# A change to a kernel

A Trainium2 kernel in Tile for eight cores. Each change is traced through the code before it is run; then its result is given, and at the end why.

## The inputs

From the reference program:

~~~python
D_MODEL = 1024
BATCH = 1
SEQ = 512
DEPTH = 1
MLA_HEADS = 8
MLA_Q_RANK = 384
MLA_KV_RANK = 256
MLA_NOPE = 64
MLA_ROPE = 32
MLA_V = 64
ROPE_BASE = 10000.0
DIFF_HEADS = 4
DIFF_D = 64
IN_SPLITS = (MLA_Q_RANK, MLA_KV_RANK, MLA_ROPE,
             2 * DIFF_HEADS * DIFF_D, 2 * DIFF_HEADS * DIFF_D, DIFF_HEADS * 2 * DIFF_D)
IN_WIDTH = sum(IN_SPLITS)
IN_OFFSETS = tuple(int(v) for v in np.cumsum(IN_SPLITS)[:-1])
REL_BUCKETS = 32
REL_MAX_DIST = 128
MEM_LEN = 256
MEM_HEADS = 4
MEM_HEAD_DIM = D_MODEL // MEM_HEADS
D_FF = 2816
Q_BLOCK = 128
ALPHA = (2.0 * DEPTH) ** 0.25
BETA = (8.0 * DEPTH) ** -0.25
LN_EPS = 1e-5
RMS_EPS = 1e-6
kernel_name = "hybrid_mla_diffattn_macaron_deepnorm"
~~~

The reference program's inputs, by name, type and shape, before any split over the cores:

~~~text
x: bfloat16 [1, 512, 1024]
mem: bfloat16 [1, 256, 1024]
rel_bias: bfloat16 [32, 8]
ffn1_w1: bfloat16 [1, 1024, 2816]
ffn1_w3: bfloat16 [1, 1024, 2816]
ffn1_w2: bfloat16 [1, 2816, 1024]
ln1_g: bfloat16 [1, 1024]
ln1_b: bfloat16 [1, 1024]
w_in: bfloat16 [1, 1024, 2208]
q_norm_g: bfloat16 [1, 384]
kv_norm_g: bfloat16 [1, 256]
w_q_b: bfloat16 [1, 384, 768]
w_kv_b: bfloat16 [1, 256, 1024]
lam_q1: bfloat16 [1, 64]
lam_k1: bfloat16 [1, 64]
lam_q2: bfloat16 [1, 64]
lam_k2: bfloat16 [1, 64]
diff_norm_g: bfloat16 [1, 128]
w_gate: bfloat16 [1, 1024, 2048]
b_gate: bfloat16 [1, 2048]
w_up_mla: bfloat16 [1, 512, 1024]
w_up_diff: bfloat16 [1, 512, 1024]
w_o: bfloat16 [1, 1024, 1024]
ln2_g: bfloat16 [1, 1024]
ln2_b: bfloat16 [1, 1024]
mem_w_q: bfloat16 [1, 1024, 1024]
mem_w_kv: bfloat16 [1, 1024, 2048]
mem_w_o: bfloat16 [1, 1024, 1024]
ln3_g: bfloat16 [1, 1024]
ln3_b: bfloat16 [1, 1024]
ffn2_w1: bfloat16 [1, 1024, 2816]
ffn2_w3: bfloat16 [1, 1024, 2816]
ffn2_w2: bfloat16 [1, 2816, 1024]
ln4_g: bfloat16 [1, 1024]
ln4_b: bfloat16 [1, 1024]
~~~

## The kernel

This version passes the check below. Parts that the changes do not touch are left out, as marked.

~~~python
import math
import numpy as np
import concourse.bass as bass
from concourse import mybir
from concourse.replica_groups import get_dma_mask_from_physical, logical_to_physical_core_id
BF = mybir.dt.bfloat16
F16 = mybir.dt.float16
F32 = mybir.dt.float32
ALU = mybir.AluOpType
ACTF = mybir.ActivationFunctionType
AX = mybir.AxisListType
GROUPS = [list(range(8))]
SHARD = ("core_a", "core_b", "hbm")
ALPHA = 2.0 ** 0.25
NEG = -1e30
def input_shard_spec():
    return {
        "rel_bias": (None, SHARD),
        "ffn1_w1": (None, None, SHARD),
        "ffn1_w3": (None, None, SHARD),
        "ffn1_w2": (None, SHARD, None),
        "ffn2_w1": (None, None, SHARD),
# ... lines 23 to 29 left out
def _bucket(n):
    n = np.maximum(n, 0)
    nf = np.maximum(n, 1).astype(np.float32)
    large = 16 + (np.log(nf / np.float32(16)) / np.float32(math.log(128 / 16)) * np.float32(16)).astype(np.int32)
    large = np.minimum(large, 31)
    return np.where(n < 16, n, large)
# ... lines 36 to 38 left out
    same = (p[:, None] % 64 == p[None, :] % 64).astype(np.float32)
# ... lines 40 to 60 left out
def kernel(tc, ins, outs):
# ... lines 62 to 71 left out
    def gate(dmas, after):
        for d in dmas:
            tc.add_manual_dep(d.ins, after.ins.name,
                              mybir.DependencyInfo(mybir.DependencyClass.Sync, mybir.DependencyReason.DATA), reason="prefetch window")
    with (
        tc.sbuf_pool(name="sb", bufs=1) as sb,
        tc.psum_pool(name="ps", bufs=1) as ps,
        tc.tile_pool(name="dr", bufs=1, space=bass.MemoryType.DRAM) as dr,
        tc.manual_schedule(),
    ):
        def st(name, shape, dt, tag=None):
            return sb.tile(shape, dt, name=name, tag=tag or name)
        def pt(name, shape, bank, dt=F32):
            return ps.tile(shape, dt, name=name, tag=f"bank{bank}")
        def kk(j):
            return j // 2 + 4 * (j % 2)
# ... lines 88 to 92 left out
        def ffn_tiles(pfx):
            w13 = st(pfx + "_w13", [128, 8, 2, 352], BF, tag="w13")
            w2 = st(pfx + "_w2", [128, 3, 1024], BF, tag="w2")
            vs = [ins[f"{pfx}_w{i}"][0].rearrange("(k p) f -> p k f", p=128) for i in (1, 3)]
            return w13, w2, vs, ins[pfx + "_w2"][0]
# ... lines 98 to 124 left out
        lamv = st("lamv", [128, 4, 64], BF)
        for i, nm in enumerate(("lam_q1", "lam_k1", "lam_q2", "lam_k2")):
            pool_e.dma_start(out=lamv[:, i, :], in_=ins[nm][0:1, :].broadcast_to([128, 64]))
        mems = st("mems", [128, 2, 1024], BF, tag="wA")
# ... lines 129 to 135 left out
        gdr = dr.tile([1, 640], BF, name="gdr")
        hank = st("hank", [128, 512], BF)
        g0 = gdr[:]
        def bias_table():
            for i in range(2):
                gps = pt(f"gps{i}", [1, 320], 6 + i)
                pe.matmul(gps[:], lhsT=relb[:], rhs=ohb[:, i * 320:(i + 1) * 320], start=True, stop=True)
                dve.tensor_copy(gsb[:, i * 320:(i + 1) * 320], gps[:])
            sp.dma_start(out=gdr[:], in_=gsb[:])
            base_loads()
# ... lines 146 to 156 left out
        def base_loads():
            sp.dma_start(out=xown[0:64, :], in_=x_rows[:, 0:512])
            sp.dma_start(out=xown[64:128, :], in_=x_rows[:, 512:1024])
            for k0 in range(0, 8, 2):
                sp.dma_start(out=winc[:, k0:k0 + 2, :], in_=win_v[:, k0:k0 + 2, 0:672])
            sp.dma_start(out=hank[:], in_=bass.AP(tensor=g0.tensor, offset=g0.offset, ap=[[1, 128], [1, 512]]))
            sp.dma_start(out=rkt[64:128, :], in_=c_rk[bass.ds(pid * 64, 64), :])
            sp.dma_start(out=part[:], in_=c_par[bass.ds(pid, 1), :, :].rearrange("o p t -> (o p) t"))
            sp.dma_start(out=wqk[:, :, 0:64], in_=win_v[:, :, bass.ds(pid * 64 + 672, 64)])
            sp.dma_start(out=wqk[:, :, 64:128], in_=win_v[:, :, bass.ds(pid * 64 + 1184, 64)])
        paced = []
        def bulk(out_ap, in_ap, after=None, pace=True):
            d = sp.dma_start(out=out_ap, in_=in_ap)
            if pace and len(paced) >= 3:
                gate([d], paced[-3])
            if after is not None:
                gate([d], after)
            paced.append(d)
        idb = st("idb", [128, 128], BF)
        dve.tensor_copy(idb[:], sqf[:, 0:128])
# ... lines 177 to 197 left out
        def x_chunk(k):
            tp = pt(f"xtp{k}", [128, 4, 128], 6 + k % 2, BF)
            for t in range(4):
                pe.transpose(tp[:, t, :], xs[:, t, k * 128:(k + 1) * 128], idb[:])
            src = tp[:].rearrange("p t c -> p (t c)")
            if k % 2 == 0:
                dve.tensor_copy(xT[:, k, :], src)
            else:
                act.copy(xT[:, k, :], src)
        LANDED = ((0, 0, 256), (1, 0, 128), (1, 128, 256))
        HB = ((4, 1), (0, 4), (5, 3))
        PIECES = ((0, 256), (256, 128), (384, 128))
        def receivers(nm):
            return [st(f"{nm}rcv{q}", [128, 8, w], BF, tag=f"rcv{q}") for q, (_, w) in enumerate(PIECES)]
        MS = ((0, 128), (128, 128), (256, 96))
        def tails(name, tag):
            t = st(name, [128, 8 * 192 + 256], BF, tag=tag)
            return t[:, 0:1536].rearrange("p (k c) -> p k c", k=8), t[:, 1536:1792]
        def pack(eng, tail, w13, k0):
            k = slice(k0, k0 + 2)
            for o, n, d in ((256, 64, 0), (320, 32, 128)):
                eng.tensor_copy(tail[:, k, d:d + 2 * n].rearrange("p k (i c) -> p k i c", i=2), w13[:, k, :, o:o + n])
        def ffn(rhs, w13, w2, nm, cc, sems, rcv, tail, tail_silu, before=None):
# ... lines 221 to 242 left out
            sl = st(nm + "sl", [128, 3, 512], BF, tag="sl")
            act.activation(sl[64:128, 2, :], hp[2][0][0:64, :], ACTF.Silu)
            rows = [slice(h * 64 + 32, h * 64 + 64) for h in range(2)]
            for h, r in enumerate(rows):
                act.activation(tail_silu[r, :], hp[2][1][h * 64:h * 64 + 32, :], ACTF.Silu)
            dve.tensor_tensor(out=aT[0:64, 2, :], in0=hp[2][0][64:128, :], in1=sl[64:128, 2, :], op=ALU.mult)
            for h, r in enumerate(rows):
                dve.tensor_tensor(out=aT[64:96, 2, h * 256:h * 256 + 256], in0=hp[2][1][r, :], in1=tail_silu[r, :], op=ALU.mult)
            for m in range(2):
                act.activation(sl[:, m, :], hp[m][0][:], ACTF.Silu)
                dve.tensor_tensor(out=aT[:, m, :], in0=hp[m][1][:], in1=sl[:, m, :], op=ALU.mult)
            if before is not None:
                before(8, 0)
            outs_ = []
            for q, (c0, w) in enumerate(PIECES):
                snd = st(f"{nm}snd{q}", [128, 8, w], BF, tag=f"snd{q}")
                per = min(512 // w, 4)
                for g in range(0, 8 // per, 2):
                    ops = [pt(f"{nm}o{q}{g + e}", [128, per, w], (6, 7, 0, 1)[g + e] if q == 0 else ((2, 3), (6, 7))[q - 1][e]) for e in range(2)]
                    for ms in ((0, 2), (1,)):
                        for e, op in enumerate(ops):
                            for s in range(per):
                                t0 = (per * (g + e) + s) * 64
                                for m in ms:
                                    n = MS[m][1]
                                    for h in range(2):
                                        pe.matmul(op[h * 64:(h + 1) * 64, s, :], lhsT=aT[0:n, m, t0:t0 + 64],
                                                  rhs=w2[0:n, m, h * 512 + c0:h * 512 + c0 + w],
                                                  start=m == 0 and s == 0, stop=m == 1, skip_group_check=True)
                    for e, op in enumerate(ops):
                        dst = snd[:, per * (g + e):per * (g + e + 1), :]
                        if e == 0:
                            act.activation(dst, op[:], ACTF.Copy, scale=0.5)
                        else:
                            evac = dve.tensor_scalar(out=dst, in0=op[:], scalar1=0.5, scalar2=None, op0=ALU.mult)
# ... lines 278 to 287 left out
        def keep_warm(n):
            if n:
                wps = pt(f"wps{warm_count[0]}", [128, 512], 0)
                warm_count[0] += 1
                for _ in range(n):
                    pe.matmul(wps[:], lhsT=idb[:], rhs=warm[:], start=True, stop=True)
        def norm(ys, nm, fill=(lambda: None, lambda: None), cols=((0, 0, 256), (1, 0, 256))):
# ... lines 295 to 297 left out
            pe.matmul(sp_[:], lhsT=avg, rhs=epsv[:, 0:2], start=True, stop=False, skip_group_check=True)
            for i, (q, c0, c1) in enumerate(cols):
                dve.bn_stats(out=bs[:, i, :], in_=ys[q][:, c0:c1])
            mv = st(nm + "mv", [128, 2], F32, tag="mv")
# ... lines 302 to 308 left out
            d2 = st(nm + "d2", [128, 1], F32, tag="d2")
            act.activation(d2[:], sp_[:, 0:1], ACTF.Square, bias=mv[:, 0:1], scale=-1.0)
            std = st(nm + "std", [128, 1], F32, tag="std")
            act.activation(std[:], sp_[:, 1:2], ACTF.Sqrt, bias=d2[:], scale=1.0)
            rstd = st(nm + "rstd", [128, 1], F32, tag="rstd")
            def finish():
                dve.reciprocal(out=rstd[:], in_=std[:])
            return mean, rstd, finish
        def table(func):
            wsil = st(f"tab{len(tabs)}", [128, 1], F32, tag="tab")
            tabs.append(0)
            act.activation(wsil[:], ones1[:], func)
        tabs = []
        ones1 = st("ones1", [128, 1], F32)
        pool_e.memset(ones1[:], 1.0)
        def ln_T(ys, nm, gi, bi, fill=None, **kw):
# ... lines 325 to 329 left out
            dve.tensor_scalar(out=xh[:, 0:256], in0=ys[0], scalar1=mean[:], scalar2=rstd[:], op0=ALU.subtract, op1=ALU.mult)
            act.activation(xh[:, 256:512], ys[1], ACTF.Identity, bias=nmr[:], scale=rstd[:])
            tps = [pt(nm + f"tp{i}", [128, n], bank, F16) for i, (n, bank) in enumerate(((256, 7), (128, 6), (64, 3), (64, 2)))]
            hT = st(nm + "hT", [128, 8, 64], F16)
            for b in range(3):
# ... lines 335 to 342 left out
            for j in (4, 7, 5, 6):
# ... lines 344 to 347 left out
                else:
                    op = act.activation(hT[:, j, :], src, ACTF.Identity, bias=o, scale=g)
            hT_ops.append(op)
            if nm != "l1":
                keep_warm(3)
            return hT
        hT_ops = []
        def residual(yt, hT, start=True):
            for q in range(2):
                for b in (2 * q, 2 * q + 1):
                    for a in range(2):
                        for h in range(2):
                            pe.matmul(yt[q][h * 64:(h + 1) * 64, (b % 2) * 128:(b % 2) * 128 + 128],
                                      lhsT=hT[:, 2 * b + h, :], rhs=alh[:, a, :],
                                      start=start and b % 2 == 0 and a == 0, stop=False, skip_group_check=True)
        def reduce8(yt, rcv, pieces=range(len(PIECES)), start=False):
            for q in pieces:
                c0, w = PIECES[q]
                for r in range(8):
                    pe.matmul(yt[c0 // 256][:, c0 % 256:c0 % 256 + w], lhsT=idb[:], rhs=rcv[q][:, r, :], start=start and r == 0 and c0 % 256 == 0, stop=r == 7, skip_group_check=True)
        gT = st("gT", [128, 56], F32)
        bgh = st("bgh", [128, 2], F32)
        dgs = st("dgs", [128, 1], F32)
        lt = st("lt", [128, 2, 64], F32)
        ls = st("ls", [128, 2], F32)
        def side():
            gtp = pt("gtp", [128, 56], 4, BF)
            pe.transpose(gtp[:], gvec[:], idb[0:56, 0:56])
            dve.tensor_copy(gT[:], gtp[:])
            dve.tensor_scalar(out=dgs[:], in0=gT[:, grow["diff_norm_g"]:grow["diff_norm_g"] + 1], scalar1=0.4, scalar2=None, op0=ALU.mult)
            dve.tensor_scalar(out=bgh[:], in0=gT[:, 54:56], scalar1=0.5, scalar2=None, op0=ALU.mult)
            dve.tensor_tensor(out=lt[:, 0, :], in0=lamv[:, 0, :], in1=lamv[:, 1, :], op=ALU.mult)
            dve.tensor_tensor(out=lt[:, 1, :], in0=lamv[:, 2, :], in1=lamv[:, 3, :], op=ALU.mult)
            dve.tensor_reduce(out=ls[:], in_=lt[:], op=ALU.add, axis=AX.X)
        def x_ahead(k, m):
            if (k, m) == (4, 0):
                bias_table()
            if k == 8:
                side()
                return
            if m == (0 if k < 4 else 2):
                for c in ((0, 1) if k == 0 else (k + 1, k + 2) if k in (1, 3, 5) else ()):
                    x_chunk(c)
            if (k, m) in ((0, 0), (2, 0), (3, 1), (4, 2)):
                pack(dve, w13ta, w13a, {0: 0, 2: 2, 3: 4, 4: 6}[k])
# ... lines 393 to 398 left out
        def hAj(j):
            return hA[j // 4][:, :, j % 4, :]
        def send_h(cc, dst, hT, sems):
            for i, (j0, d) in enumerate(dst):
                n = d.shape[2]
                inc = cc.remote_dma_broadcast_einops(d.rearrange("p r j t -> p r (j t)"),
                                                     hT[:, j0:j0 + n, :].rearrange("p j t -> p (j t)"),
                                                     remote_sem=sems[i], repeat="R p f -> S p R f")
                cc.wait_inc(sems[i], inc, acquire=[d])
        with tc.collective(replica_groups=GROUPS, shared_outs=[r[:] for r in rcv1] + [hAt[:], cA[:], kvA[:]], sems=7) as cc:
# ... lines 409 to 418 left out
            def mem_turn(bank, t, k0, n):
                tp = pt(f"mtp{bank}", [128, n, 128], bank, BF)
                for k in range(n):
                    pe.transpose(tp[:, k, :], mems[:, t, (k0 + k) * 128:(k0 + k + 1) * 128], idb[:])
                return mT[:, k0:k0 + n, t * 128:(t + 1) * 128], tp[:]
            mkv = st("mkv", [128, 512], F16)
            le = st("le", [128, 2], F32)
            table(ACTF.Sqrt)
            gate([sp.dma_start(out=wvd[:], in_=win_v[:, :, bass.ds((pid // 2) * 128 + 1696, 128)])], p_sent)
            gate([sp.dma_start(out=wqb[:], in_=ins["w_q_b"][0].rearrange("(k p) f -> p k f", p=128))], p_sent)
            gate([sp.dma_start(out=wkvb[:], in_=ins["w_kv_b"][0].rearrange("(k p) f -> p k f", p=128))], p_sent)
            gate([sp.dma_start(out=rqt[64:128, :], in_=c_rq[:, :])], p_sent)
            wgs = st("wgs", [128, 8, 256], BF)
            gate([sp.dma_start(out=wgs[:], in_=ins["w_gate"][0].rearrange("(k p) f -> p k f", p=128))], p_sent)
            wu = st("wu", [128, 8, 1024], BF, tag="wA")
            wu_v = [ins[nm][0].rearrange("(k p) f -> p k f", p=128) for nm in ("w_up_mla", "w_up_diff")]
            bulk(wu[:, 0, :], wu_v[0][:, 0, :], p_sent, False)
            sq_v = {nm: ins[nm][0].rearrange("(k p) f -> p k f", p=128) for nm in ("w_o", "mem_w_q", "mem_w_o")}
            reduce8(y1, rcv1, (0, 1))
            act.copy(*mem_turn(2, 1, 4, 4))
            reduce8(y1, rcv1, (2,))
            late = [mem_turn(1, 1, 0, 4), mem_turn(0, 0, 0, 8)]
            def mem_evac():
                act.copy(*late[0])
                dve.tensor_copy(*late[1])
            def mem_rest():
                mem_ps.append(mem_values())
            def mem_values():
                mvp = pt("mvp", [128, 2, 128], 1)
                for t in range(2):
                    for k in range(8):
                        pe.matmul(mvp[:, t, :], lhsT=mT[:, k, t * 128:(t + 1) * 128], rhs=wmv[:, k, :], start=k == 0, stop=k == 7)
                return mvp
            mkp_ = []
            def mem_keys(ks):
                if not mkp_:
                    mkp_.append(pt("mkp", [128, 256], 0))
                mkp = mkp_[0]
                for k in ks:
                    pe.matmul(mkp[:], lhsT=wmk[:, k, :], rhs=mT[:, k, :], start=k == 0, stop=k == 7)
            mem_ps = []
            h1T = ln_T(y1, "l1", grow["ln1_g"], grow["ln1_b"], (mem_evac, mem_rest), cols=LANDED)
            mem_keys(range(8))
            act.copy(mkv[:, 256:512], mem_ps[0][:].rearrange("p a b -> p (a b)"))
            act.copy(mkv[:, 0:256], mkp_[0][:])
            send_h(cc, ((0, hA[0]), (4, hA[1])), h1T, cc.sems[3:5])
            for k in (1, 2):
                bulk(wu[:, k, :], wu_v[0][:, k, :], hT_ops[-1], False)
            cpa = pt("cpa", [128, 384], 2)
            cpb = pt("cpb", [128, 384], 3)
            for j in range(8):
                pe.matmul(cpa[0:64, 0:384], lhsT=h1T[:, j, :], rhs=winc[:, kk(j), 0:384], start=j == 0, stop=j == 7)
                pe.matmul(cpb[64:128, 0:288], lhsT=h1T[:, j, :], rhs=winc[:, kk(j), 384:672], start=j == 0, stop=j == 7)
            wq = st("wq", [128, 3, 128], F16)
            wk = st("wk", [128, 2, 128], F16)
            for b in range(3):
                g = gT[:, grow["q_norm_g"] + b:grow["q_norm_g"] + b + 1]
                dve.tensor_scalar(out=wq[:, b, 0:96], in0=wqb[:, b, :], scalar1=g, scalar2=None, op0=ALU.mult)
                dve.tensor_scalar(out=wq[:, b, 96:112], in0=wqb[:, b, 80:96], scalar1=g, scalar2=None, op0=ALU.mult)
                dve.tensor_scalar(out=wq[:, b, 112:128], in0=wqb[:, b, 64:80], scalar1=g, scalar2=None, op0=ALU.mult)
            for b in range(2):
                g = gT[:, grow["kv_norm_g"] + b:grow["kv_norm_g"] + b + 1]
                dve.tensor_scalar(out=wk[:, b, :], in0=wkvb[:, b, :], scalar1=g, scalar2=None, op0=ALU.mult)
            wkm = st("wkm", [128, 2, 128], F16)
            for b in range(2):
                for i in range(2):
                    dve.tensor_scalar(out=wkm[:, b, i * 64:i * 64 + 64], in0=wk[:, b, 64:128], scalar1=part[:, i:i + 1], scalar2=None, op0=ALU.mult)
            scr = st("scr", [128, 384], BF)
            ss = st("ss", [128, 1], F32)
            act.activation(scr[64:128, 0:256], cpb[64:128, 0:256], ACTF.Square, scale=256 ** -0.5, accum_out=ss[64:128, :])
            act.activation(scr[0:64, :], cpa[0:64, :], ACTF.Square, scale=384 ** -0.5, accum_out=ss[0:64, :])
            cstd = st("cstd", [128, 1], F32)
            act.activation(cstd[:], ss[:], ACTF.Sqrt, bias=epsv[:, 2:3], scale=1.0)
            cn = st("cn", [128, 384], F16)
            dve.memset(cn[64:128, 256:320], 0.0)
            kr1 = st("kr1", [128, 32], F32)
            kr2 = st("kr2", [128, 32], F32)
            dve.tensor_tensor(out=kr1[64:128, :], in0=cpb[64:128, 256:288], in1=rkt[64:128, 0:32], op=ALU.mult)
            dve.tensor_tensor(out=kr2[64:128, 0:16], in0=cpb[64:128, 272:288], in1=rkt[64:128, 32:48], op=ALU.mult)
            dve.tensor_tensor(out=kr2[64:128, 16:32], in0=cpb[64:128, 256:272], in1=rkt[64:128, 48:64], op=ALU.mult)
            for i in range(2):
                pool_e.tensor_tensor(out=cn[64:128, 320 + 32 * i:352 + 32 * i], in0=kr1[64:128, :], in1=kr2[64:128, :], op=ALU.add)
            rc = st("rc", [128, 1], F32)
            dve.reciprocal(out=rc[:], in_=cstd[:])
            dve.tensor_scalar(out=cn[0:64, 0:384], in0=cpa[0:64, 0:384], scalar1=rc[0:64, :], scalar2=None, op0=ALU.mult)
            act.activation(cn[64:128, 0:256], cpb[64:128, 0:256], ACTF.Copy, scale=rc[64:128, :])
            act.activation(le[:], ls[:], ACTF.Exp)
            keep_warm(2)
            qps = pt("qps", [128, 512], 6)
            kps = pt("kps", [128, 512], 7)
            def diff_qk(js):
                for j in js:
                    pe.matmul(qps[0:64, :], lhsT=wqk[:, kk(j), 0:64], rhs=hAj(j), start=j == 0, stop=j == 7)
                    pe.matmul(kps[64:128, :], lhsT=wqk[:, kk(j), 64:128], rhs=hAj(j), start=j == 0, stop=j == 7)
            diff_qk(range(0, 5))
            ctp = pt("ctp", [128, 3, 128], 1, F16)
            for b in range(3):
                pe.transpose(ctp[:, b, :], cn[:, b * 128:(b + 1) * 128], idh[:])
            cT = st("cT", [128, 384], F16)
            c_sent = dve.tensor_copy(cT[:], ctp[:].rearrange("p a b -> p (a b)"))
            inc = cc.remote_dma_broadcast_einops(cA[:].rearrange("p r j t -> p r (j t)"), cT[:],
                                                 remote_sem=cc.sems[5], repeat="R p f -> S p R f")
            cc.wait_inc(cc.sems[5], inc, acquire=[cA[:]])
            inc = cc.remote_dma_broadcast_einops(kvA[:], mkv[:], remote_sem=cc.sems[6], repeat="R p f -> S p R f")
            cc.wait_inc(cc.sems[6], inc, acquire=[kvA[:]])
        nlam = st("nlam", [128, 1], F32)
        dve.scalar_tensor_tensor(out=nlam[:], in0=le[:, 1:2], scalar=-0.2, in1=le[:, 0:1], op0=ALU.add, op1=ALU.subtract)
        g4 = st("g4", [128, 2, 512], BF)
        for k in range(3, 8):
            bulk(wu[:, k, :], wu_v[k // 4][:, k % 4, :], c_sent)
        wo = st("wo", [128, 8, 1024], BF, tag="wg0")
        for k in range(5):
            bulk(wo[:, k, :], sq_v["w_o"][:, k, :])
        wmq = st("wmq", [128, 8, 1024], BF, tag="wg1")
        w13b, w2b, vs, v2 = ffn_tiles("ffn2")
        g_sent_ = []
        def load_ffn2():
            for k0 in range(0, 8, 2):
                for i in range(2):
                    bulk(w13b[:, k0:k0 + 2, i, :], vs[i][:, k0:k0 + 2, :], g_sent_[0], False)
        S_BANKS = (4, 5, 0)
        class Unit:
            def __init__(self, n_, nm, i, qT, kT, vv, extra, dst, obank):
                self.idx, self.nm, self.i, self.qT, self.kT, self.vv, self.extra, self.dst, self.obank = n_, nm + str(i), i, qT, kT, vv, extra, dst, obank
                self.n = (i + 1) * 128
            def scores(self):
                i, n = self.i, self.n
                self.s = pt(self.nm + "s", [128, 512], S_BANKS[self.idx % 3])
                pe.matmul(self.s[:, 0:n], lhsT=self.qT[:, i * 128:(i + 1) * 128], rhs=self.kT[:, 0:n], start=True, stop=False, skip_group_check=True)
                self.extra(self.s, i, n)
            def peak(self):
                n = self.n
                self.m = st(self.nm + "nm", [128, 1], F32, tag=f"nm{self.idx % 3}")
                dve.tensor_reduce(out=self.m[:], in_=self.s[:, 0:n], op=ALU.max, axis=AX.X, negate=True)
            def soft(self):
                n = self.n
                self.p = st(self.nm + "p", [128, 512], F16, tag=f"p{self.idx % 3}")
                self.l = st(self.nm + "l", [128, 1], F32, tag=f"l{self.idx % 3}")
                act.activation(self.p[:, 0:n], self.s[:, 0:n], ACTF.Exp, bias=self.m[:], scale=1.0, accum_out=self.l[:])
            def invert(self):
                self.rl = st(self.nm + "rl", [128, 1], F32, tag=f"rl{self.idx % 2}")
                dve.reciprocal(out=self.rl[:], in_=self.l[:])
            def rescale(self):
                self.invert()
                self.spread()
            def spread(self):
                self.dg = st(self.nm + "dg", [128, 128], F16, tag=f"dg{self.idx % 2}")
                dve.tensor_scalar(out=self.dg[:], in0=idh[:], scalar1=self.rl[:], scalar2=None, op0=ALU.mult)
            def turn(self):
                self.tp = pt(self.nm + "tp", [128, 512], 6 + self.idx % 2)
                for b in range(self.i + 1):
                    pe.matmul(self.tp[:, b * 128:(b + 1) * 128], lhsT=self.p[:, b * 128:(b + 1) * 128], rhs=self.dg[:], start=True, stop=True)
            def flip(self):
                self.pT = st(self.nm + "pT", [128, 512], F16, tag=f"pT{self.idx % 2}")
                if self.i == 2 and self.idx >= 4:
                    act.copy(self.pT[:, 0:self.n], self.tp[:, 0:self.n])
                else:
                    dve.tensor_copy(self.pT[:, 0:self.n], self.tp[:, 0:self.n])
            def out(self):
                i = self.i
                op = pt(self.nm + "o", [128, 128], self.obank)
                for b in range(i + 1):
                    pe.matmul(op[:], lhsT=self.vv[:, b, :], rhs=self.pT[:, b * 128:(b + 1) * 128], start=b == 0, stop=b == i)
                o_ops.append(act.copy(self.dst[:, 2 * i:2 * i + 2, :].rearrange("p s t -> p (s t)"), op[:]))
        o_ops = []
        diff_qk(range(5, 8))
        act.copy(dk[0:64, :], kps[64:128, :])
        for c in (slice(384, 512), slice(0, 384)):
            dve.tensor_scalar(out=dq[0:64, c], in0=qps[0:64, c], scalar1=0.125, scalar2=None, op0=ALU.mult)
        vps = pt("vps", [128, 4, 128], 1)
        def values(ts):
            for t in ts:
                for j in range(8):
                    for h in range(2):
                        pe.matmul(vps[h * 64:(h + 1) * 64, t, :], lhsT=hA[j // 4][:, 2 * t + h, j % 4, :], rhs=wvd[:, kk(j), :], start=j == 0, stop=j == 7)
        values((0, 1))
        vD = st("vD", [128, 4, 128], F16)
        oD = st("oD", [128, 8, 64], F16)
        rD = st("rD", [128, 8, 64], F16)
        oM = st("oM", [128, 8, 64], F16)
        rM = st("rM", [128, 8, 64], F16)
        mq = st("mq", [128, 512], F16)
        mk = st("mk", [128, 512], F16)
        vM = st("vM", [128, 4, 128], F16)
        def diff_bias(sp_, i, n):
            pe.matmul(sp_[:, 0:n], lhsT=jb, rhs=hank[:, 512 - n:512], start=False, stop=True, skip_group_check=True)
        def causal(sp_, i, n):
            pe.matmul(sp_[:, i * 128:n], lhsT=idb[:], rhs=mkb, start=False, stop=True, skip_group_check=True)
        def mla_qk():
            pool_e.tensor_copy(mk[64:128, :].rearrange("p (r t) -> p r t", r=8), cA[64:128, :, 5, :])
            U[0].rescale()
            U[0].turn()
            qp = [pt(f"qp{i}", [128, 512], (2, 7)[i]) for i in range(2)]
            for b in range(3):
                for i in range(2):
                    r = slice(64 * i, 64 * i + 64)
                    pe.matmul(qp[i][r, :], lhsT=wq[:, b, r], rhs=cA[:, :, 2 * b, :], start=b == 0, stop=b == 2)
            kp = pt("kp", [128, 512], 3)
            for b in range(2):
                pe.matmul(kp[:], lhsT=wk[:, b, :], rhs=cA[:, :, 2 * b + 1, :], start=b == 0, stop=b == 1)
            return qp, kp
        def mla_v():
            vmp = pt("vmp", [128, 4, 128], 1)
            for t in range(4):
                for b in range(2):
                    for h in range(2):
                        pe.matmul(vmp[h * 64:(h + 1) * 64, t, :], lhsT=cA[:, 2 * t + h, 2 * b + 1, :], rhs=wkm[:, b, :], start=b == 0, stop=b == 1)
            return vmp
        units = [Unit(e, "d", i, dq, dk, vD, diff_bias, oD, 3) for e, i in enumerate((3, 2, 1, 0))]
        units += [Unit(4 + e, "m", i, mq, mk, vM, causal, oM, (1, 2, 1, 2)[e]) for e, i in enumerate((3, 2, 1, 0))]
        od = st("od", [128, 4, 64], F32)
        hBt = st("hB", [128, 4096], F16, tag="winc")
        hB = {}
        for j0, n in HB:
            hB[j0] = hBt[:, j0 * 512:(j0 + n) * 512].rearrange("p (r j t) -> p r j t", r=8, j=n)
        def hBj(j):
            j0 = 0 if j < 4 else 4 if j == 4 else 5
            return hB[j0][:, :, j - j0, :]
        rcv2 = receivers("f2")
        rG = st("rG", [128, 2, 8, 64], F16)
        with tc.collective(replica_groups=GROUPS, shared_outs=[rD[:], rM[:], hBt[:], oA[:], rG[:]] + [r[:] for r in rcv2], sems=13) as cc:
            U = units
            N = len(U)
            for e in range(3):
                U[e].scores()
                if e < 2:
                    U[e].peak()
                    U[e].soft()
            values((2, 3))
            sG = st("sG", [128, 2, 8, 64], F16)
            gps_ = {}
            g_ops = []
            todo = [(g, j) for g in range(2) for j in range(8)]
            def gate_part(n):
                for _ in range(n):
                    g, j = todo.pop(0)
                    if j == 0:
                        gps_[g] = pt(f"gate{g}", [128, 512], 2 + g)
                    pe.matmul(gps_[g][:], lhsT=wgs[:, kk(j), g * 128:(g + 1) * 128], rhs=hAj(j), start=j == 0, stop=j == 7)
                    if j == 7:
                        g_ops.append(act.activation(sG[:, g], gps_[g][:].rearrange("p (r t) -> p r t", r=8), ACTF.Tanh, bias=bgh[:, g:g + 1], scale=0.5))
                    if j == 7 and g == 1:
                        send_gate(1)
            def send_gate(g):
                g_sem = cc.sems[(11, 9)[g]]
                inc = cc.remote_dma_broadcast_einops(rG[:, g], sG[:, g], remote_sem=g_sem, rearrange="R p S f -> S p R f")
                cc.wait_inc(g_sem, inc, acquire=[rG[:, g]])
            qp, kp = mla_qk()
            act.copy(vD[:], vps[:])
            for t in range(N + 1):
                if 0 < t < N - 1:
                    U[t].turn()
                if t + 2 < N:
                    U[t + 2].peak()
                    U[t + 2].soft()
                if t + 1 < N:
                    U[t + 1].invert()
                    if t == N - 2:
                        U[t].flip()
                    U[t + 1].spread()
                if t < N and t != N - 2:
                    U[t].flip()
                if t == 0:
                    dve.tensor_tensor(out=mq[64:128, :], in0=qp[1][64:128, :], in1=rqt[64:128, :], op=ALU.mult)
                    act.activation(mq[0:64, :], qp[0][0:64, :], ACTF.Copy, scale=96 ** -0.5)
                    act.copy(mk[0:64, :], kp[0:64, :])
                if t == 2:
                    act.copy(vM[:], vmp[:])
                if t == N:
                    dve.scalar_tensor_tensor(out=od[:], in0=rD[:, 1::2, :], scalar=nlam[:], in1=rD[:, 0::2, :], op0=ALU.mult, op1=ALU.add)
                if t in (6, 8):
                    gate_part(1)
                if t >= 1:
                    U[t - 1].out()
                if t == N - 2:
                    U[N - 1].turn()
                if t + 3 < N:
                    U[t + 3].scores()
                if t == 1:
                    vmp = mla_v()
                if 1 <= t <= 5:
                    gate_part(2)
                if t >= 1:
                    if t - 1 in (3, 7):
                        r, o, i = (rD, oD, 0) if t - 1 == 3 else (rM, oM, 1)
                        inc = cc.remote_dma_broadcast_einops(r[:], o[:], remote_sem=cc.sems[i], rearrange="R p S f -> S p R f")
                        cc.wait_inc(cc.sems[i], inc, acquire=[r[:]])
                        if i == 0:
                            send_gate(0)
            osq = st("osq", [128, 256], BF)
            act.activation(osq[:], od[:].rearrange("p a b -> p (a b)"), ACTF.Square)
            gate_part(3)
            oss = pt("oss", [128, 2], 0)
            for a in range(2):
                pe.matmul(oss[:, a:a + 1], lhsT=osq[:, a * 128:(a + 1) * 128], rhs=onesd[:, 0:1], start=True, stop=True)
            ors = st("ors", [128, 2], F32)
            ove = st("ove", [128, 2], F32)
            dve.tensor_scalar(out=ove[:], in0=oss[:], scalar1=1e-6, scalar2=None, op0=ALU.add)
            pool_e.tensor_tensor(out=ors[:], in0=ove[:], in1=half[:].broadcast_to([128, 2]), op=ALU.pow)
            gate_part(1)
            g_sent = g_ops[-1]
            g_sent_.append(g_sent)
            for k in (5, 6, 7):
                bulk(wo[:, k, :], sq_v["w_o"][:, k, :], o_ops[-1] if k < 7 else g_sent, False)
            wmo = st("wmo", [128, 8, 1024], BF, tag="wB")
            for w, nm in ((wmq, "mem_w_q"), (wmo, "mem_w_o")):
                for k in range(0, 8, 2):
                    bulk(w[:, k:k + 2, :], sq_v[nm][:, k:k + 2, :], g_sent, False)
            load_ffn2()
            y2 = [pt(f"y2{q}", [128, 256], 4 + q)[:] for q in range(2)]
            residual(y2, h1T)
            omp = st("omp", [128, 4, 64], F16)
            odg = st("odg", [128, 2, 128], F16)
            orb = [pt(f"orb{a}", [128, 128], 2 + a) for a in range(2)]
            odn = st("odn", [128, 4, 64], F16)
            dve.tensor_tensor(out=omp[:], in0=rM[:, 0::2, :], in1=rM[:, 1::2, :], op=ALU.add)
            def diff_norm():
                for a in range(2):
                    dve.tensor_scalar(out=odg[:, a, :], in0=idh[:], scalar1=ors[:, a:a + 1], scalar2=None, op0=ALU.mult)
                    pe.matmul(orb[a][:], lhsT=onesh[:], rhs=odg[:, a, :], start=True, stop=True)
                for a in range(2):
                    dve.scalar_tensor_tensor(out=odn[:, 2 * a:2 * a + 2, :].rearrange("p a b -> p (a b)"), in0=od[:, 2 * a:2 * a + 2, :].rearrange("p a b -> p (a b)"),
                                             scalar=dgs[:], in1=orb[a][:], op0=ALU.mult, op1=ALU.mult)
            def project(yt, zT, w, pairs):
                for j, q in pairs:
                    for h in range(2):
                        pe.matmul(yt[q][h * 64:(h + 1) * 64, :], lhsT=zT[:, j, :],
                                  rhs=w[:, j, h * 512 + q * 256:h * 512 + q * 256 + 256],
                                  start=False, stop=j == 7, skip_group_check=True)
            def up(i, src, q):
                yp = pt(f"up{i}{q}", [128, 4, 64], (6, 1, 7, 0)[2 * i + q])
                for b in range(4):
                    for m in range(q, 8, 2):
                        pe.matmul(yp[:, m // 2, :], lhsT=wu[:, 4 * i + b, m * 128:(m + 1) * 128], rhs=src[:, b, :],
                                  start=b == 0 and m == q, stop=b == 3, skip_group_check=True)
                return yp
            def gated(i, yps, z, q):
                dve.scalar_tensor_tensor(out=z[:, q::2, :], in0=rG[:, q, 4 * i:4 * i + 4, :],
                                         scalar=1.0, in1=yps[:], op0=ALU.add, op1=ALU.mult)
            z0, z = [st(nm, [128, 8, 64], F16) for nm in ("z0", "z1")]
            u0 = [up(0, omp, 0)]
            diff_norm()
            u0.append(up(0, omp, 1))
            u1 = [up(1, odn, q) for q in range(2)]
            for q in range(2):
                gated(0, u0[q], z0, q)
                gated(1, u1[q], z, q)
                s_ = slice(q, 8, 2)
                dve.tensor_tensor(out=z[:, s_, :], in0=z0[:, s_, :], in1=z[:, s_, :], op=ALU.add)
            project(y2, z, wo, [(j, q) for j in (0, 2, 4, 6) for q in range(2)] + [(j, q) for q in range(2) for j in (1, 3, 5, 7)])
            table(ACTF.Sqrt)
            h2T = ln_T(y2, "l2", grow["ln2_g"], grow["ln2_b"])
            table(ACTF.Exp)
            mqT = st("mqT", [128, 8, 64], F16)
            mqp = [pt(f"mqp{g}", [128, 4, 64], 2 + g) for g in range(2)]
            y3 = [pt(f"y3{q}", [128, 256], 4 + q)[:] for q in range(2)]
            mnm = st("mnm", [128, 2], F32)
            mp = st("mp", [128, 2, 256], F16)
            ml = st("ml", [128, 2], F32)
            mrl = st("mrl", [128, 2], F32)
            mpT = st("mpT", [128, 2, 2, 128], F16)
            moT = st("moT", [128, 8, 64], F16)
            dg = [st(f"mdg{a}", [128, 128], F16) for a in range(2)]
            rb = st("mrb", [128, 2, 128], F32, tag="hm")
            for g in range(2):
                for js in (range(0, 4), range(4, 8)):
                    for m in range(4 * g, 4 * g + 4):
                        for j in js:
                            pe.matmul(mqp[g][:, m % 4, :], lhsT=wmq[:, kk(j), m * 128:(m + 1) * 128], rhs=h2T[:, j, :],
                                      start=j == 0 and m % 4 == 0, stop=j == 7, skip_group_check=True)
                dve.tensor_scalar(out=mqT[:, 4 * g:4 * g + 4, :], in0=mqp[g][:], scalar1=1.0 / 16, scalar2=None, op0=ALU.mult)
            for a in range(2):
                msp = pt(f"msp{a}", [128, 256], (1, 0)[a])
                for c in range(2):
                    for h in range(2):
                        m = 2 * (2 * a + h) + c
                        pe.matmul(msp[h * 64:(h + 1) * 64, :], lhsT=mqT[:, m, :], rhs=kvA[:, m, 0:256], start=c == 0, stop=c == 1)
                dve.tensor_reduce(out=mnm[:, a:a + 1], in_=msp[:], op=ALU.max, axis=AX.X, negate=True)
                act.activation(mp[:, a, :], msp[:], ACTF.Exp, bias=mnm[:, a:a + 1], scale=1.0, accum_out=ml[:, a:a + 1])
            for a in range(2):
                mtp = pt(f"mtp_{a}", [128, 2, 128], 2 + a)
                for c in range(2):
                    pe.matmul(mtp[:, c, :], lhsT=mp[:, a, c * 128:(c + 1) * 128], rhs=idh[:], start=True, stop=True)
                act.copy(mpT[:, a, :, :], mtp[:])
                dve.reciprocal(out=mrl[:, a:a + 1], in_=ml[:, a:a + 1])
                dve.tensor_scalar(out=dg[a][:], in0=idh[:], scalar1=mrl[:, a:a + 1], scalar2=None, op0=ALU.mult)
                if a == 0:
                    residual(y3, h2T)
                mrp = pt(f"mrp{a}", [128, 128], (1, 0)[a])
                pe.matmul(mrp[:], lhsT=onesh[:], rhs=dg[a][:], start=True, stop=True)
                act.copy(rb[:, a, :], mrp[:])
            for a in range(2):
                mop = pt(f"mop{a}", [128, 4, 64], 6 + a)
                for m in range(4 * a, 4 * a + 4):
                    hd = m // 2
                    for c in range(2):
                        pe.matmul(mop[:, m % 4, :], lhsT=kvA[:, m, 256 + c * 128:256 + (c + 1) * 128],
                                  rhs=mpT[:, a, c, (hd % 2) * 64:(hd % 2) * 64 + 64], start=c == 0, stop=c == 1)
                dve.tensor_tensor(out=moT[:, 4 * a:4 * a + 4, :].rearrange("p (h c) t -> p h c t", c=2), in0=mop[:].rearrange("p (h c) t -> p h c t", c=2),
                                  in1=rb[:, a, :].rearrange("p (h o t) -> p h o t", h=2, o=1).broadcast_to([128, 2, 2, 64]), op=ALU.mult)
            project(y3, moT, wmo, [(j, q) for j in range(4) for q in range(2)] + [(j, q) for q in range(2) for j in range(4, 8)])
            table(ACTF.Sqrt)
            h3T = ln_T(y3, "l3", grow["ln3_g"], grow["ln3_b"])
            bulk(w2b[:, 0:2, :], v2[0:256, :].rearrange("(k p) d -> p k d", p=128), hT_ops[-1], False)
            bulk(w2b[0:96, 2, :], v2[256:352, :], hT_ops[-1], False)
            for i, nm in enumerate(("ln4_g", "ln4_b")):
                for h in range(2):
                    bulk(g4[h * 64:(h + 1) * 64, i, :], ins[nm][0:1, h * 512:(h + 1) * 512].broadcast_to([64, 512]), hT_ops[-1], False)
            table(ACTF.Silu)
            w13t, tl2 = tails("w13t", "wA")
            for k0 in (0, 2, 4):
                pack(pool_e, w13t, w13b, k0)
            send_h(cc, [(j0, hB[j0]) for j0, _ in HB], h3T, cc.sems[2:4] + cc.sems[10:11])
            pack(pool_e, w13t, w13b, 6)
            keep_warm(2)
            ffn(hBj, w13b, w2b, "f2", cc, cc.sems[4:7], rcv2, tail=w13t, tail_silu=tl2)
            table(ACTF.Sqrt)
            y4 = [pt("y40", [128, 256], 4)[:], pt("y41", [128, 128], 5)[:], pt("y42", [128, 128], 1)[:]]
            xo = st("xo", [128, 512], F32)
            xo3 = st("xo3", [128, 512], BF)
            def gather4(q, start):
                for r in range(8):
                    pe.matmul(y4[q], lhsT=idb[:], rhs=rcv2[q][:, r, :], start=start and r == 0, stop=r == 7, skip_group_check=True)
            gather4(0, True)
            gather4(1, True)
            for b in range(4):
                for a in range(2):
                    for h in range(2):
                        d = y4[max(b - 1, 0)][h * 64:(h + 1) * 64, (128 if b == 1 else 0):(256 if b == 1 else 128)]
                        pe.matmul(d, lhsT=h3T[:, 2 * b + h, :], rhs=alh[:, a, :], start=b == 3 and a == 0, stop=False, skip_group_check=True)
            gather4(2, False)
            mean, rstd, finish = norm(y4, "l4", cols=((0, 0, 256), (1, 0, 128), (2, 0, 128)))
            o_parts = []
            for i, (o, n) in enumerate(((0, 256), (256, 128), (384, 128))):
                s = slice(o, o + n)
                dve.scalar_tensor_tensor(out=xo[:, s], in0=y4[i], scalar=mean[:], in1=g4[:, 0, s], op0=ALU.subtract, op1=ALU.mult)
                if i == 0:
                    finish()
                dve.scalar_tensor_tensor(out=xo3[:, s], in0=xo[:, s], scalar=rstd[:], in1=g4[:, 1, s], op0=ALU.mult, op1=ALU.add)
                if i != 1:
                    o_parts.append((oA[:, i // 2], xo3[:, 128 * i:128 * i + 256], cc.sems[(7, 12, 8)[i]]))
            for arm in tc.SwitchCoreId([mybir.EngineType.Pool]):
                me = arm.logical % 8
                cores = [logical_to_physical_core_id(arm.logical - me + r, arm.node_id_4, trn_type="TRN2") for r in range(8)]
                masks = [get_dma_mask_from_physical(c, cores[0]) for c in cores]
                for dst, src, sem in o_parts if me else ():
                    cc.remote_dma(dst[:, me, :], src, remote_sem=sem, pid=cores[0] % 8, routing_id=arm.pa.rid, dma_engine_mask=masks[me])
                if me == 0:
                    for dst, src, sem in o_parts:
                        cc.wait_inc(sem, sum(bin(k).count("1") for k in masks[1:]), acquire=[dst])
        ov = out[0].rearrange("(r t) (h q c) -> h q t r c", r=8, h=2, q=2)
        for q, h, eng in ((0, 0, sp), (0, 1, sp), (1, 0, sp), (1, 1, act)):
            o = h * 512 + q * 256
            eng.dma_start(out=out[0, 0:64, o:o + 256], in_=xo3[h * 64:h * 64 + 64, q * 256:q * 256 + 256])
        for q in range(2):
            for h, eng in enumerate((sp, act)):
                eng.dma_start(out=ov[h, q][:, 1:8, :], in_=oA[h * 64:h * 64 + 64, q, 1:8, :])
~~~

## The check

Each version is built for the chip and then run in the instruction-level simulator with its race detector on. The run must end, and the outputs must be finite and agree with the reference within bounds. A version can fail by a data race, a semaphore race, a deadlock, NaN or inf, wrong values, a read of memory that it has not written, or a refusal by the build. The simulator fills memory that was never written with NaN and refuses most reads of bytes that still belong to an earlier tile. Tile gives a tile its slot at its first write; tiles of one tag take their slots in the order in which the code first writes them, while other ready work may be reordered; a deadlock over slots is found when the kernel is built.

## Change 1, to the kernel above

~~~diff
--- before.py
+++ after.py
@@ -656,9 +656,13 @@
                         gps_[g] = pt(f"gate{g}", [128, 512], 2 + g)
                     pe.matmul(gps_[g][:], lhsT=wgs[:, kk(j), g * 128:(g + 1) * 128], rhs=hAj(j), start=j == 0, stop=j == 7)
                     if j == 7:
+                        gates_done.append(g)
+            gates_done = []
+            def gate_out():
+                for g in gates_done:
                         g_ops.append(act.activation(sG[:, g], gps_[g][:].rearrange("p (r t) -> p r t", r=8), ACTF.Tanh, bias=bgh[:, g:g + 1], scale=0.5))
-                    if j == 7 and g == 1:
-                        send_gate(1)
+                        send_gate(g)
+                gates_done.clear()
             def send_gate(g):
                 g_sem = cc.sems[(11, 9)[g]]
                 inc = cc.remote_dma_broadcast_einops(rG[:, g], sG[:, g], remote_sem=g_sem, rearrange="R p S f -> S p R f")
@@ -696,17 +700,16 @@
                     U[t + 3].scores()
                 if t == 1:
                     vmp = mla_v()
-                if 1 <= t <= 5:
+                if 2 <= t <= 5:
                     gate_part(2)
                 if t >= 1:
                     if t - 1 in (3, 7):
                         r, o, i = (rD, oD, 0) if t - 1 == 3 else (rM, oM, 1)
                         inc = cc.remote_dma_broadcast_einops(r[:], o[:], remote_sem=cc.sems[i], rearrange="R p S f -> S p R f")
                         cc.wait_inc(cc.sems[i], inc, acquire=[r[:]])
-                        if i == 0:
-                            send_gate(0)
             osq = st("osq", [128, 256], BF)
             act.activation(osq[:], od[:].rearrange("p a b -> p (a b)"), ACTF.Square)
+            gate_out()
             gate_part(3)
             oss = pt("oss", [128, 2], 0)
             for a in range(2):
@@ -715,7 +718,8 @@
             ove = st("ove", [128, 2], F32)
             dve.tensor_scalar(out=ove[:], in0=oss[:], scalar1=1e-6, scalar2=None, op0=ALU.add)
             pool_e.tensor_tensor(out=ors[:], in0=ove[:], in1=half[:].broadcast_to([128, 2]), op=ALU.pow)
-            gate_part(1)
+            gate_part(3)
+            gate_out()
             g_sent = g_ops[-1]
             g_sent_.append(g_sent)
             for k in (5, 6, 7):
~~~

### Trace

1. Hunks in order.
   - Hunk 1: `gate_part` no longer issues the Tanh at `j == 7`; it appends `g` to `gates_done`. A new `gate_out()` issues the Tanh from `gps_[g]` into `sG[:, g]`, then `send_gate(g)`, for every listed gate. Touches PSUM tags bank2 (`gate0`) and bank3 (`gate1`), `sG`, `g_ops`, and semaphores 11 and 9.
   - Hunk 2: in the unit loop, `1 <= t <= 5` becomes `2 <= t <= 5`, and the `send_gate(0)` after the `rD` broadcast is removed. A `gate_out()` is added after the `osq` Square.
   - Hunk 3: the final `gate_part(1)` becomes `gate_part(3)`, followed by a second `gate_out()`, before `g_sent = g_ops[-1]`.

2. Does the number of parts still come to 16? `todo` holds 2 x 8 = 16 pairs. The old count is 5 x 2 at t = 1..5, 1 at t = 6, 1 at t = 8, then 3 and 1, which is 16. The new count is 4 x 2 at t = 2..5, which is 8, then 1 + 1, then 3 + 3, which is 16. No `pop` on an empty list occurs, and no chain is left open.

3. Do the new names exist when they are used? `gates_done = []` follows the definition of `gate_part` but precedes its first call at t = 2. `send_gate` is defined before the first `gate_out()` call. The first `gate_out()` sees [0], because gate 0 ends at t = 5. The second sees [1], because gate 1's `j = 7` is the last pop. Each gate is therefore evaluated and sent once, and `g_ops[-1]` is gate 1's Tanh, as `g_sent` needs.

4. Do the semaphores still pair? `send_gate(0)` uses `cc.sems[11]` and `send_gate(1)` uses `cc.sems[9]`, once each, each followed by its own `wait_inc` with `acquire=[rG[:, g]]`. The only reads of `rG` are in `gated`, which comes later. Moving the gate 0 send later puts it before the `rG` reads still, so no wait is lost by the removed `send_gate(0)`.

5. Now the lifetime of the PSUM tiles. `gps_[g] = pt(f"gate{g}", [128, 512], 2 + g)` puts gate 0 in tag bank2 and gate 1 in tag bank3. The pool is `tc.psum_pool(name="ps", bufs=1)`, so each tag has one slot, and a later tile of the tag gets it only when the earlier tile's accessors are done.

   Other users of bank2 around here: `qp0`, written in `mla_qk` and read at t = 0 by `act.activation(mq[0:64, :], qp[0][0:64, :], ...)`; then the outputs of the m units, whose `obank` is `(1, 2, 1, 2)[e]`. Units 4, 5, 6, 7 thus use banks 1, 2, 1, 2. After the loop, `orb0` uses bank2.

6. The old order on bank2, by hand. Gate 0's parts run at t = 1, 2, 3, 4, and its Tanh follows in the code at t = 4. Unit 5 calls `out()` at t = 6 through `U[t - 1].out()`, and takes bank2 after that Tanh. The slot passes cleanly.

7. The new order on bank2. At t = 2, `gate_part(2)` first writes `gate0` (parts 0, 1); t = 3, 4, 5 write parts 2 to 7. At t = 5 part 7 only appends 0. No read of `gate0` is in the code yet.

   At t = 6, `gate_part(1)` writes gate 1's part 0 into bank3. Next `U[5].out()` creates `pt(self.nm + "o", [128, 128], 2)` and its first `pe.matmul(op[:], ...)` asks for bank2's slot. `gate0` still has a reader to come, the Tanh in `gate_out()`, which stands after the loop.

8. Can that slot be freed before the matmul needs it? The release of `gate0` waits for all its accessors, the Tanh included. On ScalarE, the code order after t = 5 is: the rest of t = 6 with unit 5's `o_ops.append(act.copy(self.dst..., op[:]))`, then t = 7 and t = 8, then the `osq` Square, then the Tanh. The Trainium skill's PSUM page states that the ScalarE queue is strict FIFO, so an issued Tanh behind that copy cannot pass it.

   The chain closes: unit 5's matmul waits for the release of `gate0`; the release waits for the Tanh; the Tanh stands behind unit 5's copy on ScalarE; and the copy reads what unit 5's matmul writes.

9. Could the scheduler lift the Tanh ahead of the copy? By data alone the Tanh needs only the eight gate 0 matmuls, `bgh` and `sG`, so it would be ready after t = 5. But the body runs under `tc.manual_schedule()`, whose name says that code order is the schedule. If so, nothing moves the Tanh. This is the one point on which the finding depends, since reordering of ready work would break the cycle.

   There is a second, independent chain. Unit 7's `oM` output must also pass bank2, and `od` needs `rD`; the Square precedes the Tanh on ScalarE. Neither helps free `gate0`, and the copies of units 6 and 7 stand ahead of the Tanh too.

10. Bank3 for comparison. `kp` is read at t = 0; the d units (0 to 3) use `obank` 3 and call `out()` at t = 1..4; gate 1 first writes at t = 6, after all of them. Its Tanh comes in the second `gate_out()`, and the next bank3 tile is `orb1`, written in `diff_norm()` later still. This bank is in order.

    Bank 0: `oss` follows the scores tiles as before. Delaying the start of gate 0 from t = 1 to t = 2 only moves it further behind the `qp0` reads.

11. Operand checks: the Tanh has the same PSUM input, `bgh` bias and `sG` output as before. The chain of eight matmuls per gate keeps `start=j == 0`, `stop=j == 7`. Between the `gate_part` calls the new `gate_out()` adds no TensorE work. Nothing here is illegal.

12. Weighing. Count, names, semaphores and bank3 hold. Bank2 does not: with one slot, unit 5's output at t = 6 needs the bank while `gate0`'s only reader is placed after the loop, behind that unit's own copy on ScalarE. In code order this is a circular wait, and a slot cycle is found when the kernel is built. No stale read or wrong value can come first, since the slot is not handed over. The forecast is a deadlock; the remaining doubt is a scheduler that lifts the Tanh.

Verdict before the run: it deadlocks (chance of passing: 7 in 100).

### Result

The version deadlocked.

~~~text
concourse.bass_interp.DeadlockException: Deadlock detected!
Tile m2o_1075 (needed by I-1076, InstMatmult from kernel.py::581) is waiting for a slot of tag 'bank2' of pool 'ps' (bufs=1); all of that tag's slots are held by gate0_990.
If the tiles on a line above must be live at the same time, raise bufs= for their tag or give some of them another tag.
Core 0, ins I-1077, InstMatmult from kernel.py::581 deadlocked waiting for instruction I-1076, InstMatmult from kernel.py::581 to start in instruction I-1077
Core 0, ins I-1078, InstMatmult from kernel.py::581 deadlocked waiting for instruction I-1077, InstMatmult from kernel.py::581 to start in instruction I-1078
Core 0, ins I-1079, InstTensorCopy from kernel.py::582 deadlocked waiting for instruction I-1078, InstMatmult from kernel.py::581 to complete in instruction I-1079
Core 0, ins I-1081, InstMatmult from kernel.py::570 deadlocked waiting for instruction I-1078, InstMatmult from kernel.py::581 to start in instruction I-1081
Core 0, ins I-1083, InstTensorCopy from kernel.py::576 deadlocked waiting for instruction I-1081, InstMatmult from kernel.py::570 to complete in instruction I-1083
Core 0, ins I-1085, InstMatmult from kernel.py::581 deadlocked waiting for instruction I-1081, InstMatmult from kernel.py::570 to start in instruction I-1085
Core 0, ins I-1087, InstTensorCopy from kernel.py::582 deadlocked waiting for instruction I-1086, InstMatmult from kernel.py::581 to complete in instruction I-1087
Core 0, ins I-1087, InstTensorCopy from kernel.py::582 deadlocked waiting for instruction I-1079, InstTensorCopy from kernel.py::582 to start in instruction I-1087
Core 0, ins I-1088, InstTensorScalarPtr from kernel.py::692 deadlocked waiting for instruction I-1083, I
~~~

## Trying a fix

Steps 7 and 8 found this. `gate0_990` holds `bank2`; `m2o_1075` is unit 5's output, requested by I-1076, with its copy at I-1079. The message is cut within the line of I-1088. Units 5 and 7 need another bank; `bank1` already serves units 4 and 6, and the late Tanh can stay.

~~~diff
--- before.py
+++ after.py
@@ -626,5 +626,5 @@
             return vmp
         units = [Unit(e, "d", i, dq, dk, vD, diff_bias, oD, 3) for e, i in enumerate((3, 2, 1, 0))]
-        units += [Unit(4 + e, "m", i, mq, mk, vM, causal, oM, (1, 2, 1, 2)[e]) for e, i in enumerate((3, 2, 1, 0))]
+        units += [Unit(4 + e, "m", i, mq, mk, vM, causal, oM, 1) for e, i in enumerate((3, 2, 1, 0))]
         od = st("od", [128, 4, 64], F32)
         hBt = st("hB", [128, 4096], F16, tag="winc")
~~~

Between `gate0` and `orb0` no other tile now asks for `bank2`. On `bank1`, `vmp` is read at t = 2 and the four outputs follow at t = 5 to 8, each waiting only for the previous unit's copy, already ahead on ScalarE; `up01` comes after them. `bank3` keeps its order. The new risk is a fault that the deadlock hid, in the later gate 0 send, whose semaphore and acquire are unchanged. That risk looks small. Chance of passing: 90 in 100.

The patched version passed the check.

The run confirms that no slot cycle, race or wrong value remains in the simulator; the patched version was not run on a chip. The patch cures the fault for the check. It gives up the alternation of output banks. "each waiting only for the previous unit's copy" is false: unit 4's output waits for the `vmp` read, and every output needs its `pT`.

## Why change 1 failed

The deciding rule is that a tag with one slot passes it on only after the holder's last access. It comes from `bufs=1` in `tc.psum_pool`, and the message of the failing run bears it out. Before the change, gate 0's Tanh was issued inside `gate_part` at t = 4, ahead of unit 5's output at t = 6, and that order protected the same lines.

On a chip. The build stops while the instructions are being ordered, so no program exists and nothing reaches a chip.

The trace in hindsight. The forecast of a deadlock was right, and steps 7 and 8 decided it.

Step 9 is false in "There is a second, independent chain". Unit 7's output needs the same bank2 slot and would wait for the same late Tanh, so that chain is not independent of the first. `od` needs `rD`, sent at t = 4 from units 0 to 3, none of which takes bank2 for its output.

Step 9 also rested on a guess, that `tc.manual_schedule()` keeps code order. The result settles that doubt for this case: the Tanh was not lifted ahead of the copies. The counts of 16 parts, and of gate 0's parts at t = 2 to 5, hold on recount. The patched version keeps those counts and the late Tanh, and it passed once the m units' outputs left bank2.

To carry over. When a change moves a tile's last access later, list the first writes of the later tiles of the same one-slot tag. Check that the moved access waits for none of them, for example through data, through a slot, or by standing on its own engine behind an instruction that does. Under `tc.manual_schedule()`, take the code order as each engine's order for this check.
